# A change to a kernel

A Trainium2 kernel in raw Bass for eight cores. Each change is traced through the code before it is run; then its result is given, and at the end why.

## The inputs

From the reference program:

~~~python
D_MODEL = 1024
BATCH = 1
SEQ = 512
DEPTH = 1
N_META = 16
CHUNK = 64
PAD = CHUNK - N_META
M_HEADS = 4
R_HEADS = 4
HEAD_DIM = D_MODEL // (M_HEADS + R_HEADS)
M_WIDTH = M_HEADS * HEAD_DIM
R_WIDTH = R_HEADS * HEAD_DIM
MIX_WIDTH = M_WIDTH + R_WIDTH
PROJ_WIDTH = 4 * M_WIDTH + 4 * R_WIDTH + 2 * M_HEADS
PEER_HEADS = 8
PEER_KEYS = 128
PEER_EXPERTS = PEER_KEYS * PEER_KEYS
PEER_TOPK = 16
PEER_QDIM = 256
PEER_TOKEN_BLOCK = 256
ROPE_BASE = 10000.0
EPS = 1e-6
kernel_name = "hymba_mlstm_retnet_peer_block"
F32 = jnp.float32
_drawn_inputs = setup_inputs
def setup_inputs(seed: int = 0) -> dict:
    key = jax.random.key(seed)
    ks = jax.random.split(key, 16)
    nrm = jax.random.normal
    x = nrm(ks[0], (BATCH, SEQ, D_MODEL), F32)
    meta_tokens = nrm(ks[1], (N_META, D_MODEL), F32)
    norm1_w = 1.0 + 0.01 * nrm(ks[2], (DEPTH, D_MODEL), F32)
    w_in = nrm(ks[3], (DEPTH, D_MODEL, PROJ_WIDTH), F32) * D_MODEL ** -0.5
    i_bias = 0.1 * nrm(ks[4], (DEPTH, M_HEADS), F32)
    f_bias = jnp.linspace(3.0, 6.0, M_HEADS, dtype=F32)[None, :] + 0.01 * nrm(ks[5], (DEPTH, M_HEADS), F32)
    gate_bias = jnp.concatenate([i_bias, f_bias], axis=-1)
    m_norm_w = 1.0 + 0.01 * nrm(ks[6], (DEPTH, M_WIDTH), F32)
    r_norm_w = 1.0 + 0.01 * nrm(ks[7], (DEPTH, R_WIDTH), F32)
    w_out = nrm(ks[8], (DEPTH, MIX_WIDTH, D_MODEL), F32) * MIX_WIDTH ** -0.5
    norm2_w = 1.0 + 0.01 * nrm(ks[9], (DEPTH, D_MODEL), F32)
    peer_w_query = nrm(ks[10], (DEPTH, D_MODEL, PEER_HEADS * PEER_QDIM), F32) * D_MODEL ** -0.5
    peer_sub_keys = nrm(ks[11], (DEPTH, 2, PEER_KEYS, PEER_QDIM // 2), F32) * (PEER_QDIM // 2) ** -0.5
    peer_w_down = nrm(ks[12], (DEPTH, PEER_EXPERTS, D_MODEL), F32) * D_MODEL ** -0.5
    peer_w_up = nrm(ks[13], (DEPTH, PEER_EXPERTS, D_MODEL), F32) * PEER_HEADS ** -0.5
    final_norm_w = 1.0 + 0.01 * nrm(ks[14], (D_MODEL,), F32)
    return {"x": x, "meta_tokens": meta_tokens, "norm1_w": norm1_w, "w_in": w_in,
            "gate_bias": gate_bias, "m_norm_w": m_norm_w, "r_norm_w": r_norm_w, "w_out": w_out,
            "norm2_w": norm2_w, "peer_w_query": peer_w_query, "peer_sub_keys": peer_sub_keys,
            "peer_w_down": peer_w_down, "peer_w_up": peer_w_up, "final_norm_w": final_norm_w}
def setup_inputs(seed=0):
    import zlib
    import numpy as np
    out = dict(_drawn_inputs(seed))
    spreads = {}
    factors = {'m_norm_w': 23.843, 'r_norm_w': 41.726, 'norm2_w': 21.29, 'final_norm_w': 33.123}
    for name, (base, spread) in spreads.items():
        noise = np.random.default_rng([zlib.crc32(name.encode()), seed]).standard_normal(out[name].shape)
        drawn = base * np.exp(spread * noise) if base else spread * noise
        out[name] = __import__('jax').numpy.asarray(drawn.astype(out[name].dtype))
    for name, factor in factors.items():
        out[name] = (out[name] * factor).astype(out[name].dtype)
    return out
~~~

## The kernel

This version passes the check below. Parts that the changes do not touch are left out, as marked.

~~~python
import math
from contextlib import ExitStack
import concourse.bass as bass
from concourse import mybir
F32 = mybir.dt.float32
F32R = mybir.dt.float32r
F16 = mybir.dt.float16
BF16 = mybir.dt.bfloat16
U32 = mybir.dt.uint32
ALU = mybir.AluOpType
ACT = mybir.ActivationFunctionType
AX = mybir.AxisListType
CORES = 8
P = 128
D = 1024
KD = D // P
SEQ = 512
META = 16
PAD = 16
TOK = PAD + META + SEQ
NQ = SEQ // CORES
MH, RH = 4, 4
NH = MH + RH
HQ = MH * NQ
# ... lines 25 to 31 left out
SMALL = 32
ROWS = [SMALL, P, P, P, P]
KT = len(ROWS)
# ... lines 35 to 38 left out
FIRST_ROWS, SECOND_ROWS, THIRD_ROWS = (slice(n * SMALL, (n + 1) * SMALL) for n in range(3))
STACK = slice(0, 3 * SMALL)
BIG = slice(1, KT)
KHALF = TOK // 2
S_BANK = [4, 6]
U_BANK = [6, 2]
OWN_AT = 288
# ... lines 46 to 53 stand in the diff
G_FIRST = TOK // 2
RING = 8
B_Q = 0
B_KM = B_Q + KD + 1
B_KR_LAST = B_KM + MH
B_KR = [B_KM - 1] + list(range(B_KR_LAST, B_KR_LAST + RH - 1))
B_O = B_KR_LAST + RH - 1
B_V = B_O + KD
B_WO = B_V + NH
B_PQ = B_WO + NH
# ... lines 64 to 68 left out
C_END = C_PAST + NQ
GRING = 9
DRING = 4
# ... lines 72 to 91 stand in the diff
                      keys_in, consts_in, gate_consts, rope_in, ret_in, w_experts, out):
    ctx = ExitStack()
    with ctx:
        def sb(name, shape, dt=F32, scope=ctx):
            return scope.enter_context(nc.sbuf_tensor(name, shape, dt))
        def sem(name):
            return ctx.enter_context(nc.semaphore(name))
# ... lines 99 to 107 left out
        ident = sb("ident", [P, P])
# ... lines 109 to 111 left out
        own_rstd = sb("own_rstd", [P, 2])
# ... lines 113 to 119 left out
        wk_h, wk_l, gain2, h_res, h_gained, fgain, hg = share_place(
            "wk_place", [("wk_h", [P, 2, D], F32R), ("wk_l", [P, 2, D], F32R)],
            [(n, [P, D // 2], F32) for n in ("gain2", "h_res", "h_gained", "fgain")] + [("hg", [P, D], F32)])
        with ExitStack() as mixer_rows:
            xn_h = sb("xn_h", [P, KT, D], F32R, mixer_rows)
            with ExitStack() as region:
                x_cols = sb("x_cols", [P, KD, TOK], scope=region)
# ... lines 127 to 145 stand in the diff
        for i, slot in enumerate(PQ_SLOT):
# ... lines 147 to 153 stand in the diff
            [("gmask", [P, 2, TOPK, NQ], F32), ("diag", [P, DRING, NQ], F32), ("junk2", [P, D // 2], BF16),
             ("query_rows", [P, 2, 2 * P], F32), ("qx", [P, 2, 2 * P], F32), ("sc", [P, 2, 2, NKEY], F32)])
# ... lines 156 to 173 left out
        rope, xt2, y = share_place("rope_place", [("rope", [P, 2, TOK], F32)], [("xt2", [P, KD // 2, 2, NQ], F32), ("y", [P, NH, NQ], F32)])
        xq = sb("xq", [P, KD, NQ])
        ret = sb("ret", [P, 2, TOK])
        gb = sb("gb", [G_ROWS, 1])
# ... lines 178 to 189 left out
        ps = ctx.enter_context(nc.psum_tensor("ps", [P, 8, 512], F32))
        x_loaded = [sem(f"x_loaded{t}") for t in range(KT)]
# ... lines 192 to 194 left out
        first_loaded, wg_loaded, const_loaded, rope_loaded, ret_loaded, table_loaded = (
            sem(n) for n in ("first_loaded", "wg_loaded", "const_loaded", "rope_loaded", "ret_loaded", "table_loaded"))
# ... lines 197 to 199 left out
        q_rows_ready, q_tr = sem("q_rows_ready"), sem("q_tr")
        wv_loaded = [sem(f"wv_loaded{g}") for g in range(2)]
        w_used, k_hi, k_first, k_lo, k_done, k_turned = (sem(n) for n in ("w_used", "k_hi", "k_first", "k_lo", "k_done", "k_turned"))
        act_step, dve_step = sem("act_step"), sem("dve_step")
        nt_sum, nt_r, nt_rows, nt_hi, nt_lo, xq_ready, own_r_ready, xn_hi, xn_split = (
            sem(n) for n in ("nt_sum", "nt_r", "nt_rows", "nt_hi", "nt_lo", "xq_ready", "own_r_ready", "xn_hi", "xn_split"))
# ... lines 206 to 209 left out
        s_done, p_ready, p_turned, p_hi, p_lo, sr_done, pr_ready, pr_turned, pr_hi, pr_lo = (
            sem(n) for n in ("s_done", "p_ready", "p_turned", "p_hi", "p_lo", "sr_done", "pr_ready", "pr_turned", "pr_hi", "pr_lo"))
# ... lines 212 to 226 left out
        def tile_cols(t):
            return slice(T0[t], T0[t] + ROWS[t])
        def token_rstd(r, t):
            return rstd_rep[0:r, t, 0:1]
        def token_rstd_sq(r, t):
# ... lines 232 to 236 left out
        def pair(j):
            return slice(j * P, (j + 1) * P)
# ... lines 239 to 249 left out
        q_rows = hx[:, :, :].rearrange("p g n -> p (g n)")
        query_part = [ap[:, :, :].rearrange("p g n -> p (g n)") for ap in (hx, tmp, hsq, og)]
        def halves(ap):
# ... lines 253 to 260 stand in the diff
        def _(sp):
            def load_block(b):
                n = ring_use(b)
                if n >= RING:
                    before = RINGED[n - RING]
                    if before == B_KR[0]:
                        sp.wait_ge(k_first, 1)
                    elif before in B_KR:
                        sp.wait_ge(k_lo, B_KR.index(before))
                    else:
                        sp.wait_ge(w_used, blocks_used(before))
                sp.dma_start(raw[:, n % RING, :], w_blocks[b, :, :]).then_inc(w_loaded[n % RING], 16)
            def load_tokens(t):
                sp.dma_start(xf[0:ROWS[t], t, :], x_keys[tile_cols(t), :]).then_inc(x_loaded[t], 16)
            sp.dma_start(gain_col[:, :], gain1_in).then_inc(first_loaded, 16)
            for n in range(KD // 2):
# ... lines 277 to 294 stand in the diff
            for b in range(B_O, B_O + 3):
                load_block(b)
            sp.dma_start(head_gain[:, :, :], head_gain_in).then_inc(table_loaded, 16)
            sp.dma_start(keys_t[:, :, :], keys_in).then_inc(table_loaded, 16)
            for b in range(B_O + 3, B_V):
                load_block(b)
            sp.wait_ge(s_done, 2)
            for h in range(NH):
                sp.dma_start(wv[:, h, :], w_blocks[B_V + h, :, :]).then_inc(wv_loaded[h // MH], 16)
            sp.dma_start(h_res[:, :], x_own_in).then_inc(res_loaded, 16)
            sp.dma_start(gain2[:, :], gain2_in).then_inc(res_loaded, 16)
            sp.dma_start(fgain[:, :], final_gain).then_inc(res_loaded, 16)
            for b in range(B_WO, B_PQ):
                load_block(b)
            def load_queries(i):
                for n in range(4):
                    sp.dma_start(query_place(i)[:, n, :], w_blocks[B_PQ + 4 * i + n, :, :]).then_inc(pq_loaded[i], 16)
            sp.wait_ge(pa_done, KD // 2)
            load_queries(0)
            sp.wait_ge(w_used, blocks_used(B_V + MH - 1))
            load_queries(2)
            sp.wait_ge(pa_done, 2 * (KD // 2))
            load_queries(1)
            sp.wait_ge(w_used, blocks_used(B_WO - 1))
            load_queries(3)
            sp.wait_ge(f_dve, 1)
            sp.dma_start(out[:, 0:512], hg[0:NQ, 0:512]).then_inc(stored, 16)
            sp.wait_ge(stored, 32)
        @block.gpsimd
        def _(pool):
            def split_low(h):
                pool.wait_ge(k_hi, h + 1)
                nc.gpsimd.tensor_tensor(wk_l[:, h % 2, :], raw[:, ring_use(B_KR[h]) % RING, :], wk_h[:, h % 2, :].bitcast(F32),
                                        ALU.subtract).then_inc(k_lo, 1)
            nc.gpsimd.memset(ident[:, :], 1.0).then_inc(ident_ready, 1)
# ... lines 330 to 336 left out
            for n in range(PAIRS * TOPK):
# ... lines 338 to 342 left out
                if 2 * n == PQ_SLOT[1]:
                    pool.wait_ge(w_used, blocks_used(B_PQ + 7))
# ... lines 345 to 350 left out
        def _(act):
            own = [0]
            def link(ins):
                own[0] += 1
                ins.then_inc(act_step, 1)
                act.wait_ge(act_step, own[0])
            nc.scalar.preload_act_table_set("natural_log_exp_and_others")
            def high_cols(k):
# ... lines 359 to 362 left out
                nc.scalar.mul(xt_h[:, k, :], x_cols[:, k, :], gain_col[:, k:k + 1]).then_inc(nt_hi, 1)
            def token_sums(n):
                t = NORM_OF[n]
                r = ROWS[t]
                act.wait_ge(x_loaded[t], 16)
                if n >= 1:
                    act.wait_ge(nt_sum, n)
                nc.scalar.activation(junk[0:r, :], xf[0:r, t, :], ACT.Square, accum_out=sums[0:r, t:t + 1]).then_inc(nt_sum, 1)
            def token_rstds():
                act.wait_ge(nt_sum, KT)
                for r, ts in ((P, BIG), (SMALL, slice(0, 1))):
                    last = nc.scalar.activation(sums[0:r, ts], sums[0:r, ts], ACT.Ln, bias=EPS, scale=1.0 / D)
                link(last)
                for r, ts in ((P, BIG), (SMALL, slice(0, 1))):
                    count = ts.stop - ts.start
                    nc.scalar.activation(rstd_sq[0:r, ts], sums[0:r, ts], ACT.Exp, scale=-1.0).then_inc(nt_r, 1)
                    nc.scalar.activation(rstd_rep[0:r, ts, :], sums[0:r, ts].unsqueeze(2).broadcast_to([r, count, MH]), ACT.Exp, scale=-0.5).then_inc(nt_r, 1)
            def high_rows(n):
                t = NORM_OF[n]
                act.wait_ge(x_loaded[t], 16)
                if t == 0:
                    nc.scalar.copy(xn_h[SECOND_ROWS, t, :], xf[FIRST_ROWS, t, :])
                nc.scalar.copy(xn_h[0:ROWS[t], t, :], xf[0:ROWS[t], t, :]).then_inc(xn_hi, 1)
            def split_high(h):
                b = ring_use(B_KR[h])
                act.wait_ge(w_loaded[b % RING], 16 * (b // RING + 1))
                if h >= 2:
                    act.wait_ge(k_done, h - 1)
                nc.scalar.copy(wk_h[:, h % 2, :], raw[:, b % RING, :]).then_inc(k_hi, 1)
# ... lines 392 to 397 left out
                    act.wait_ge(wg_loaded, 16)
                    nc.scalar.copy(wg_split[:, :, 0, :], wg[:, :, :]).then_inc(wg_hi, 1)
# ... lines 400 to 417 stand in the diff
            for t in range(KT):
                bank, at = ROWS_AT[t]
                nc.scalar.copy(rstd_row[:, tile_cols(t)], ps[0:MH, bank, at:at + ROWS[t]])
            for dst, bank in ((slice(0, G_FIRST), 6), (slice(G_FIRST, TOK), 7)):
                for gate, row in ((gf, F_ROW), (gi, 0)):
# ... lines 423 to 436 stand in the diff
                act.wait_ge(qr_done, b + 1)
                nc.scalar.copy(query_part[b], ps[:, QP_BANK + b, :]).then_inc(qr_ready, 1)
            for b in range(4):
                high_qp(b)
            def decay(j):
                act.wait_ge(u_done, j + 1)
                nc.scalar.activation(halves(prob[:, j, :]), both(U_BANK[j]), ACT.Exp, bias=own_col[:, j:j + 1]).then_inc(d_exp, 1)
            act.wait_ge(u_done, 1)
            link(nc.scalar.copy(own_col[:, 0:2], ps[:, U_BANK[0] + 1, OWN_AT:OWN_AT + 2]))
# ... lines 446 to 458 stand in the diff
                for k in range(2 * b, 2 * b + 2):
                    ins = nc.scalar.mul(paT[:, g, k, :], ps[:, PX_BANKS[g][b], (k % 2) * HQ:(k % 2 + 1) * HQ], gain_col[:, k:k + 1])
                ins.then_inc(pa_ready, 1)
            def head_rstd(g):
                act.wait_ge(mean_ready, g + 1)
                for j in range(2):
                    last = nc.scalar.activation(hsq[:, g, pair(j)], hx[:, g, pair(j)], ACT.Square, bias=hstat[:, g, 1, j:j + 1],
                                                accum_out=hstat[:, g, 2, j:j + 1])
                link(last)
                link(nc.scalar.activation(hstat[:, g, 2, :], hstat[:, g, 2, :], ACT.Ln, bias=EPS, scale=1.0 / P))
                nc.scalar.activation(hstat[:, g, 3, :], hstat[:, g, 2, :], ACT.Exp, scale=-0.5).then_inc(hr_ready, 1)
# ... lines 470 to 482 stand in the diff
            head_rstd(0)
            read_weighted(1, 1)
# ... lines 485 to 489 left out
            def read_side(s):
                if s == 0:
                    act.wait_ge(side_done, 1)
                else:
                    act.wait_ge(w_used, blocks_used(B_PQ + 3))
# ... lines 495 to 498 left out
            def read_query(i):
                act.wait_ge(w_used, blocks_used(B_PQ + 4 * i + 3))
# ... lines 501 to 514 left out
            nc.scalar.activation(out_halves(junk2[:, :]), sums_of_both, ACT.Square, accum_out=sums[:, KT:KT + 1]).then_inc(h_squared, 1)
# ... lines 516 to 529 left out
            def expert_diagonal(i, k):
# ... lines 531 to 537 left out
                nc.scalar.mul(diag[:, n % DRING, :], gmask[:, i % 2, k, :], acts[:, i, k:k + 1]).then_inc(diag_ready, 1)
# ... lines 539 to 550 left out
            nc.scalar.activation(junk2[:, :], ps[:, 6, :], ACT.Square, accum_out=sums[:, KT + 2:KT + 3]).then_inc(y_squared, 1)
            act.wait_ge(y_summed, 1)
            link(nc.scalar.activation(sums[:, KT + 3:KT + 4], ps[:, 7, 0:1], ACT.Ln, bias=EPS, scale=1.0 / D))
            nc.scalar.activation(rstd[:, KT + 1:KT + 2], sums[:, KT + 3:KT + 4], ACT.Exp, scale=-0.5).then_inc(f_r, 1)
            act.wait_ge(f_dve, 1)
            nc.scalar.dma_start(out[:, 512:D], hg[NQ:P, 0:512]).then_inc(stored, 16)
        @block.vector
        def _(dve):
# ... lines 559 to 564 left out
            def link(ins):
                step(ins)
                behind()
            def low_cols(k):
                dve.wait_ge(nt_hi, k + 1)
                nc.vector.scalar_tensor_tensor(xt_l[:, k, :], x_cols[:, k, :], gain_col[:, k:k + 1], xt_h[:, k, :].bitcast(F32),
                                               ALU.mult, ALU.subtract).then_inc(nt_lo, 1)
            def low_tokens(n):
                t = NORM_OF[n]
                dve.wait_ge(xn_hi, n + 1)
                low_rows = xn_h[THIRD_ROWS, t, :] if t == 0 else xn_l[:, t, :]
                nc.vector.tensor_tensor(low_rows, xf[0:ROWS[t], t, :], xn_h[0:ROWS[t], t, :].bitcast(F32), ALU.subtract).then_inc(xn_split, 1)
            for k in range(KD):
                low_cols(k)
                if k == 1:
                    dve.wait_ge(wg_hi, 1)
                    nc.vector.tensor_tensor(wg_split[:, :, 1, :], wg[:, :, :], wg_split[:, :, 0, :].bitcast(F32), ALU.subtract).then_inc(wg_lo, 1)
            dve.wait_ge(k_hi, 1)
# ... lines 583 to 590 stand in the diff
                nc.vector.tensor_tensor(two_tiles(qp_l, b), ps[:, QP_BANK + b, :], two_tiles(qp_h, b).bitcast(F32), ALU.subtract).then_inc(qp_lo, 1)
            def turn_keys(h):
                slot = h % 2
                dve.wait_ge(k_done, h + 1)
                if h >= 2:
                    dve.wait_ge(sr_done, 1)
                src = ps[:, 2 * slot:2 * slot + 2, 0:KHALF]
                for a, b in ((high, low), (low, high)):
# ... lines 599 to 609 stand in the diff
            for dst, bank in ((slice(0, G_FIRST), 6), (slice(G_FIRST, TOK), 7)):
                for gate, row in ((gf, F_ROW), (gi, 0)):
                    part = slice(G_ROWS + row, G_ROWS + row + MH)
                    last = nc.vector.tensor_tensor(gate[:, dst], gate[:, dst], ps[part, bank, 0:dst.stop - dst.start], ALU.add)
            link(last)
            link(nc.vector.tensor_tensor(g_rows[:, 0:2, :], g_rows[:, 0:2, :], rstd_row.unsqueeze(1).broadcast_to([MH, 2, TOK]), ALU.mult))
# ... lines 616 to 628 stand in the diff
                                        rope[src, 1, OWN].unsqueeze(1).broadcast_to([P // 2, RH, NQ]), ALU.mult)
            link(nc.vector.tensor_tensor(per_head(qrot[:, :]), per_head(qT[:, 1, :]), rope[:, 0, OWN].unsqueeze(1).broadcast_to([P, RH, NQ]), ALU.mult))
            nc.vector.tensor_tensor(qrot[:, :], qrot[:, :], prob[:, 0, 0:HQ], ALU.add).then_inc(rot_ready, 1)
            past = consts[:, C_PAST:C_PAST + NQ]
            def weigh_memory(j):
                dve.wait_ge(d_exp, j + 1)
                link(nc.vector.tensor_tensor(prob[:, j, OWN], prob[:, j, OWN], past, ALU.mult))
                dve.wait_ge(s_done, j + 1)
                nc.vector.scalar_tensor_tensor(halves(prob[:, j, :]), both(S_BANK[j]), SCALE, halves(prob[:, j, :]), ALU.mult, ALU.mult,
                                               accum_out=hsum[:, j:j + 1]).then_inc(p_ready, 1)
# ... lines 639 to 652 stand in the diff
                for j in range(2):
                    values = ps[:, V_BANK[g], pair(j)]
                    scale, by = (rden[:, j:j + 1], og[:, 0, pair(j)]) if g == 0 else (1.0, consts[:, C_ONE:C_ONE + P])
                    last = nc.vector.scalar_tensor_tensor(hx[:, g, pair(j)], values, scale, by, ALU.mult, ALU.mult, accum_out=hstat[:, g, 0, j:j + 1])
                link(last)
                nc.vector.tensor_scalar(hstat[:, g, 1, :], hstat[:, g, 0, :], -1.0 / P, None, ALU.mult).then_inc(mean_ready, 1)
# ... lines 659 to 663 left out
            def head_outputs(g):
                dve.wait_ge(hr_ready, g + 1)
                behind()
                nc.vector.tensor_tensor(by_pair(tmp[:, g, :]), by_pair(tmp[:, g, :]), hstat[:, g, 3, :].unsqueeze(2).broadcast_to([P, 2, P]),
                                        ALU.mult).then_inc(yn_ready, 1)
            dve.wait_ge(ret_loaded, 16)
            weigh_retention(0)
# ... lines 671 to 676 stand in the diff
            dve.wait_ge(g_log, 1)
            nc.vector.tensor_tensor(gi, gi, rstd_row, ALU.add).then_inc(g_u, 1)
            turn_keys(3)
# ... lines 680 to 682 left out
            dve.wait_ge(floor_ready, 1)
            dve.wait_ge(p_ready, 2)
# ... lines 685 to 698 stand in the diff
            head_outputs(1)
            dve.wait_ge(res_loaded, 48)
            for half in range(2):
                if half == 0:
                    dve.wait_ge(out_first, 1)
                else:
                    dve.wait_ge(w_used, blocks_used(B_PQ - 1))
                cols = slice(half * 2 * P, (half + 1) * 2 * P)
                nc.vector.tensor_tensor(h_gained[:, cols], ps[:, OUT_BANK[half], 0:2 * P], gain2[:, cols], ALU.mult).then_inc(hg_ready, 1)
# ... lines 708 to 711 left out
            def route(i):
# ... lines 713 to 729 left out
                if i == 0:
                    nc.vector.tensor_tensor(eidx[:, 0, 0:1], topf[:, 0, 0:1], topf[:, 1, 0:1], ALU.add).then_inc(best_routed, 1)
# ... lines 732 to 750 left out
                nc.vector.tensor_tensor(dist[:, i, :], tv[:, :], tv[:, 0:1].broadcast_to([P, TOPK]), ALU.subtract).then_inc(dist_ready, 1)
                behind()
                experts(i, 1)
            def experts(i, half):
# ... lines 755 to 765 left out
                done = 1 if i == half == 0 else 0
                nc.vector.tensor_copy(eidx[:, i, half * TOP8 + done:(half + 1) * TOP8], sel[:, half, done:TOP8]).then_inc(routed, 1)
# ... lines 768 to 772 left out
            def gate_mask(i):
# ... lines 774 to 779 left out
                nc.vector.tensor_tensor(gmask[:, i % 2, :, :], consts[:, C_MASK:C_MASK + NQ].unsqueeze(1).broadcast_to(full),
                                        gates[:, i, :].unsqueeze(2).broadcast_to(full), ALU.mult).then_inc(gated, 1)
# ... lines 782 to 793 left out
            nc.vector.scalar_tensor_tensor(hg[:, 0:512], ps[:, 6, :], rstd[:, KT + 1:KT + 2], fgain[:, :], ALU.mult, ALU.mult).then_inc(f_dve, 1)
        @block.tensor
        def _(pe):
# ... lines 797 to 800 left out
            def block_of(b):
                n = ring_use(b)
                if B_V <= b < B_WO:
                    pe.wait_ge(wv_loaded[(b - B_V) // MH], 16 * MH)
                    return wv[:, b - B_V, :]
                if b >= B_PQ:
                    i, part = divmod(b - B_PQ, 4)
# ... lines 808 to 811 left out
            def own_columns_times(b0, bank, ks):
                for k in ks:
                    w = block_of(b0 + k)
                    for half in range(2):
                        ins = nc.tensor.matmul(column_tile(bank, half), xq[:, k, :], w[:, half * 512:(half + 1) * 512], start=k == 0, stop=k == KD - 1)
                    ins.then_inc(w_used, 1)
            pe.wait_ge(wg_lo, 1)
            for k in range(KD):
                pe.wait_ge(nt_lo, k + 1)
# ... lines 821 to 824 left out
            def retention_keys(h, cs=range(2)):
                pe.wait_ge(*((k_lo, h) if h else (k_first, 1)))
                if h >= 2:
                    pe.wait_ge(k_turned, h - 1)
                for c in cs:
                    cols = slice(c * KHALF, (c + 1) * KHALF)
                    for k in range(KD):
                        w = slice(k * P, (k + 1) * P)
                        ins = three(ps[:, 2 * (h % 2) + c, 0:KHALF], (wk_h[:, h % 2, w], wk_l[:, h % 2, w]), (xt_h[:, k, cols], xt_l[:, k, cols]),
                                    k == 0, k == KD - 1)
                if cs[-1] == 1:
# ... lines 836 to 841 stand in the diff
            for t in range(KT):
                r = ROWS[t]
                bank, at = ROWS_AT[t]
                nc.tensor.matmul(ps[0:MH, bank, at:at + r], rstd_rep[0:r, t, :], ident[0:r, 0:r], start=True, stop=True)
            bank, at = OWN_RSTD_AT
            last_half = slice(OWN0, OWN0 + NQ)
# ... lines 848 to 856 stand in the diff
                ins = nc.tensor.transpose(ps[:, QT_BANK, h * P:(h + 1) * P], q_rows[:, h * P:(h + 1) * P], ident[:, :])
            ins.then_inc(q_tr, 1)
            retention_keys(3, range(1, 2))
            def retention_scores(j):
                if j == 0:
                    pe.wait_ge(rot_ready, 1)
                else:
                    pe.wait_ge(k_turned, RH)
# ... lines 865 to 872 left out
            turned = [block_of(B_KM + h) for h in range(MH)]
            pe.wait_ge(q_ready, 1)
            for j in range(2):
                if j == 1:
                    pe.wait_ge(pr_ready, 1)
                for half in range(2):
                    for odd in range(2):
                        h = 2 * j + odd
                        ins = nc.tensor.matmul(column_tile(QP_BANK + 2 * j + half, odd), qT[:, 0, h * NQ:(h + 1) * NQ], turned[h][:, half * 512:(half + 1) * 512],
                                               start=True, stop=True)
# ... lines 883 to 890 stand in the diff
                    at = (k % 2) * HQ + j * P
                    part, in_part = query_part[2 * j + k // 4], slice(k % 4 * P, (k % 4 + 1) * P)
# ... lines 893 to 899 stand in the diff
                    for k in range(KD):
                        if j == c == 0 and k % 2 == 0:
                            pe.wait_ge(qp_lo, k // 2 + 1)
                        ins = three(ps[:, S_BANK[j] + c, 0:KHALF], (qp_h[:, k, pair(j)], qp_l[:, k, pair(j)]), (xt_h[:, k, cols], xt_l[:, k, cols]),
                                    k == 0, k == KD - 1)
                ins.then_inc(s_done, 1)
            def spread_gates(j):
                if j == 1:
                    pe.wait_ge(k_turned, RH)
                else:
                    pe.wait_ge(qp_lo, 4)
                    pe.wait_ge(g_u, 1)
                    for odd in range(2):
                        part = slice(odd * NQ, (odd + 1) * NQ)
                        for n in range(2):
                            at = OWN_AT + 2 * n
                            nc.tensor.matmul(ps[part, U_BANK[0] + 1, at:at + 2], own_rows[:, n, :], ident[0:MH, odd:MH:2], start=True, stop=True)
                at = TOK + 2 * j * P + NQ
# ... lines 918 to 942 stand in the diff
                        pe.wait_ge(*before[k])
                    w = slice(k * P, (k + 1) * P)
                    at = (k % 2) * HQ
                    out_ap = ps[:, PX_BANKS[g][k // 2], at:at + HQ]
                    nc.tensor.matmul(out_ap, xn_h[STACK, 0, w], p_h[STACK, 0, :], start=True, stop=False)
                    for t in range(1, KT):
# ... lines 949 to 951 left out
            def head_values(g):
# ... lines 953 to 961 left out
                ins.then_inc(w_used, MH)
            def turn_heads(g):
                pe.wait_ge(yn_ready, g + 1)
                for j in range(2):
                    ins = nc.tensor.transpose(ps[:, Y_BANK, g * HQ + j * P:g * HQ + (j + 1) * P], tmp[:, g, pair(j)], ident[:, :])
                ins.then_inc(y_tr, 1)
            def residual(bank):
# ... lines 969 to 980 stand in the diff
            weighted_tokens(1, pr_h, pr_l, range(2, KD))
            turn_heads(0)
            pe.wait_ge(res_loaded, 48)
            for group in range(2):
                for half in range(2):
                    nc.tensor.matmul(column_tile(OUT_BANK[group], half)[:, 0:2 * P], ident[:, half * NQ:(half + 1) * NQ],
                                     h_res[:, group * 2 * P:(group + 1) * 2 * P], start=True, stop=False)
            head_values(1)
            def out_rows(h, group):
# ... lines 990 to 993 left out
                if group == 1:
                    ins.then_inc(w_used, 1)
# ... lines 996 to 1014 left out
            def first_query(part, side, ks):
                pe.wait_ge(xt2_second if part else xt2_first, 1)
# ... lines 1017 to 1023 left out
            def turn_first(side):
                pe.wait_ge(query_read, side + 1)
                nc.tensor.transpose(turned_query(0, side), query_rows[:, 0, side * P:(side + 1) * P], ident[:, :]).then_inc(q_turned, 1)
            def expert_query(i):
                for part in range(2):
# ... lines 1029 to 1033 left out
                    ins.then_inc(w_used, 2)
            def turn_queries(i):
                pe.wait_ge(query_read, i + 2)
                for half in range(2):
                    nc.tensor.transpose(turned_query(i, half), query_rows[:, i % 2, half * P:(half + 1) * P], ident[:, :]).then_inc(q_turned, 1)
# ... lines 1039 to 1050 left out
            first_query(1, 1, all_k[2:]).then_inc(w_used, 4)
# ... lines 1052 to 1054 left out
            nc.tensor.matmul(ps[:, 7, 1:2], consts[:, C_MASK:C_MASK + 2 * NQ], sums[:, KT:KT + 1], start=True, stop=True).then_inc(h_summed, 1)
            for half in range(2):
                part = slice(half * NQ, (half + 1) * NQ)
                nc.tensor.matmul(ps[:, 1 - half, :], consts[part, C_MASK:C_MASK + 2 * NQ], h_gained[part, :], start=True, stop=True).then_inc(doubled, 1)
# ... lines 1059 to 1081 left out
            nc.tensor.matmul(ps[:, 7, 0:1], consts[:, C_MASK:C_MASK + 2 * NQ], sums[:, KT + 2:KT + 3], start=True, stop=True).then_inc(y_summed, 1)
def shape_constants(np):
# ... lines 1084 to 1091 left out
    ret = np.zeros((2, NQ, RH // 2, TOK), f32)
# ... lines 1093 to 1096 left out
    gate_consts, rope = [], []
# ... lines 1098 to 1109 left out
        rope.append(np.stack([np.cos(ang), sin], axis=1).astype(f32))
    return consts, ret.reshape(P, RH // 2, TOK), gate_consts, rope
def kernel(x, meta_tokens, norm1_w, w_in, gate_bias, m_norm_w, r_norm_w, w_out, norm2_w,
# ... lines 1113 to 1126 left out
    part = [w_in0[:, n * MH * P:(n + 1) * MH * P] for n in range(8)]
# ... lines 1128 to 1133 left out
    consts, ret, gate_consts, rope = shape_constants(np)
# ... lines 1135 to 1167 left out
~~~

## The check

Each version is built for the chip and then run in the instruction-level simulator with its race detector on. The run must end, and the outputs must be finite and agree with the reference within bounds. A version can fail by a data race, a semaphore race, a deadlock, NaN or inf, wrong values, a read of memory that it has not written, or a refusal by the build. The simulator fills memory that was never written with NaN and refuses most reads of bytes that still belong to an earlier tile.

## Change 1, to the kernel above

~~~diff
--- before.py
+++ after.py
@@ -46,8 +46,8 @@
 ROWS_AT = [(6, KHALF), (6, KHALF + SMALL), (7, KHALF), (5, 0), (5, P)]
 OWN_RSTD_AT = (5, 2 * P)
 R_BANK = [6, 4]
-TURN_BANK = 6
-TURN_SMALL = 4
+TURN_BANK = [6, 2]
+TURN_SMALL = [4, 5]
 NORM_OF = [KT - 1] + list(range(KT - 1))
 F_ROW = 32
 G_ROWS = 2 * F_ROW
@@ -72,20 +72,21 @@
 WARM_FROM = PH // 2 * TOPK - 8
 WARM_BANK = 5
 QP_BANK = 4
-PX_BANKS = [[2, 3, 0, 1], [5, 7, 6, 4]]
+PX_BANKS = [[1, 6, 7, 0], [2, 3, 4, 5]]
 O_BANK = 0
 Q_BANK = 4
 QT_BANK = 5
-V_BANK = [2, 1]
-Y_BANK = 3
+V_BANK = [6, 1]
+Y_BANK = 7
 OUT_BANK = [0, 2]
 FIRST_BANK = [4, 5]
-PQ_SLOT = [14, 10]
+PR_AT = 4 * D
+PQ_SLOT = [10, 14]
 def gather_at(i, k):
     return i * TOPK + k
 def blocks_used(b):
     return b + 1 if b < B_KM else b if b < B_KR_LAST else b + 1 - RH
-RINGED = [*B_KR[:3], *range(B_Q, B_Q + KD), B_KR[3], *range(B_KM, B_KM + MH), *range(B_O, B_V), *range(B_WO, B_PQ)]
+RINGED = [*B_KR[:3], *range(B_Q, B_Q + 4), B_KR[3], *range(B_Q + 4, B_Q + KD), *range(B_KM, B_KM + MH), *range(B_O, B_V), *range(B_WO, B_PQ)]
 def ring_use(b):
     return RINGED.index(b) if b in RINGED else None
 def mixer_peer_kernel(nc, x_keys, x_turned, x_own_in, w_blocks, w_gates, gate_bias, head_gain_in, gain1_in, gain2_in, final_gain,
@@ -127,19 +128,21 @@
             xn_l = sb("xn_l", [P, KT, D], F32R, mixer_rows)
             with ExitStack() as region:
                 xf = sb("xf", [P, KT, D], scope=region)
-                junk = sb("junk", [P, D], scope=region)
                 wg = sb("wg", [P, KD, G_ROWS], scope=region)
                 wg_split = sb("wg_split", [P, KD, 2, G_ROWS], F32R, region)
             with ExitStack() as region:
-                krot = sb("krot", [P, 2, TOK], scope=region)
-                pr_h = sb("pr_h", [P, KT, HQ], F32R, region)
-                pr_l = sb("pr_l", [P, KT, HQ], F32R, region)
-                kshift = sb("kshift", [P, 2, TOK], scope=region)
-                prob = sb("prob", [P, 2, TOK], scope=region)
                 with ExitStack() as inner:
                     g_rows = sb("g_rows", [MH, 5, TOK], scope=inner)
-                pm_h = sb("pm_h", [P, KT, HQ], F32R, region)
-                pm_l = sb("pm_l", [P, KT, HQ], F32R, region)
+                with ExitStack() as inner:
+                    pm_h = sb("pm_h", [P, KT, HQ], F32R, inner)
+                    pm_l = sb("pm_l", [P, KT, HQ], F32R, inner)
+                sb("behind_gates", [P, 5 * TOK], scope=region)
+                prob = sb("prob", [P, 2, TOK], scope=region)
+                sb("behind_prob", [P, PR_AT - 7 * TOK], scope=region)
+                pr_h = sb("pr_h", [P, KT, HQ], F32R, region)
+                krot = sb("krot", [P, 2, TOK], scope=region)
+                kshift = sb("kshift", [P, 2, TOK], scope=region)
+                pr_l = sb("pr_l", [P, KT, HQ], F32R, region)
         with ExitStack() as region:
             rows = sb("rows", [P, GRING, 2, D], scope=region)
         pq_early = []
@@ -147,7 +150,7 @@
             with ExitStack() as region:
                 sb(f"before_pq{i}", [P, slot, D], scope=region)
                 pq_early.append(sb(f"pq{i}", [P, 4, D], scope=region))
-        sb("row_place", [P, 2 * KT * D + max(4 * TOK + 5 * KT * HQ, 11 * TOK + 2 * KT * HQ, (KT + 2) * D + 3 * KD * G_ROWS)])
+        sb("row_place", [P, 2 * KT * D + max(PR_AT + 4 * TOK + 2 * KT * HQ, (KT + 2) * D + 3 * KD * G_ROWS)])
         qp_h, qp_l, paT, gmask, diag, junk2, query_rows, qx, sc = share_place(
             "qp_place", [("qp_h", [P, KD, HQ], F32R), ("qp_l", [P, KD, HQ], F32R)],
             [("paT", [P, 2, KD, HQ], F32)],
@@ -253,8 +256,11 @@
             return ap.rearrange("p (c n) -> p c n", c=2)
         def both(bank):
             return ps[:, bank:bank + 2, 0:KHALF]
-        turned_big = ps[:, TURN_BANK:TURN_BANK + 2, :].rearrange("p b (t n) -> p (b t) n", n=HQ)
-        turned_small = ps[FIRST_ROWS, TURN_SMALL, 0:HQ]
+        def turned_tile(g, t):
+            if t == 0:
+                return ps[FIRST_ROWS, TURN_SMALL[g], 0:HQ]
+            return ps[:, TURN_BANK[g] + (t - 1) // 2, (t - 1) % 2 * HQ:((t - 1) % 2 + 1) * HQ]
+        junk = x_cols[:, :, :].rearrange("p k t -> p (k t)")[:, 0:D]
         def two_tiles(ap, b):
             return ap[:, 2 * b:2 * b + 2, :].rearrange("p k n -> p (k n)")
         @block.sync
@@ -277,18 +283,18 @@
                 sp.dma_start(x_cols[:, 2 * n:2 * n + 2, :], x_turned[:, 2 * n:2 * n + 2, :]).then_inc(xt_loaded[n], 16)
                 if n == 0:
                     sp.dma_start(wg[:, :, :], w_gates).then_inc(wg_loaded, 16)
+                if n == 2:
+                    load_block(B_KR[0])
             sp.dma_start(gb[:, :], gate_bias).then_inc(gb_loaded, 16)
-            load_block(B_KR[0])
             load_block(B_KR[1])
+            sp.dma_start(rope[:, :, :], rope_in).then_inc(rope_loaded, 16)
+            load_block(B_KR[2])
             sp.dma_start(consts[:, :], consts_in).then_inc(const_loaded, 16)
             sp.dma_start(gconst[:, :], gate_consts).then_inc(const_loaded, 16)
             for t in NORM_OF:
                 load_tokens(t)
-            sp.dma_start(rope[:, :, :], rope_in).then_inc(rope_loaded, 16)
-            load_block(B_KR[2])
-            for b in range(B_Q, B_Q + KD):
+            for b in (*range(B_Q, B_Q + 4), B_KR[3], *range(B_Q + 4, B_Q + KD)):
                 load_block(b)
-            load_block(B_KR[3])
             sp.dma_start(ret[:, :, :], ret_in).then_inc(ret_loaded, 16)
             for b in range(B_KM, B_KM + MH):
                 load_block(b)
@@ -400,18 +406,18 @@
             split_high(0)
             split_high(1)
             token_sums(0)
+            high_rows(0)
             token_sums(1)
-            high_rows(0)
-            token_sums(2)
+            split_high(2)
             high_rows(1)
-            token_sums(3)
-            token_sums(4)
+            for n in range(2, KT):
+                token_sums(n)
+                high_rows(n)
             token_rstds()
-            for n in range(2, KT):
-                high_rows(n)
-            split_high(2)
+            split_high(3)
             gi, gf, gt, rstd_row = (g_rows[:, n, :] for n in (0, 1, 2, 4))
             act.wait_ge(nt_rows, 1)
+            act.wait_ge(xn_split, KT)
             bank, at = OWN_RSTD_AT
             nc.scalar.copy(own_rstd[:, 0:1], ps[:, bank, at:at + 1]).then_inc(own_r_ready, 1)
             nc.scalar.activation(own_rstd[:, 1:2], ps[:, bank, at:at + 1], ACT.Copy, scale=-1.0).then_inc(own_r_ready, 1)
@@ -423,14 +429,13 @@
                     part = slice(row, row + MH)
                     last = nc.scalar.copy(gate[:, dst], ps[part, bank, 0:dst.stop - dst.start])
             last.then_inc(g_hi, 1)
+            act.wait_ge(own_r_ready, 2)
+            act.wait_ge(w_used, KD)
+            nc.scalar.mul(q_rows, ps[:, Q_BANK, :], own_rstd[:, 0:1]).then_inc(q_rows_ready, 1)
             act.wait_ge(g_an, 1)
             link(nc.scalar.activation(gt, gt, ACT.Exp))
             nc.scalar.activation(gt, gt, ACT.Ln, bias=1.0).then_inc(g_ln, 1)
             nc.scalar.activation(rstd_row, rstd_row, ACT.Ln).then_inc(g_log, 1)
-            act.wait_ge(own_r_ready, 2)
-            act.wait_ge(w_used, KD)
-            nc.scalar.mul(q_rows, ps[:, Q_BANK, :], own_rstd[:, 0:1]).then_inc(q_rows_ready, 1)
-            split_high(3)
             act.wait_ge(q_tr, 1)
             nc.scalar.copy(qT[:, :, :].rearrange("p g (h q) -> p h g q", q=NQ), ps[:, QT_BANK, :].rearrange("p (h g q) -> p h g q", g=2, q=NQ)).then_inc(q_ready, 1)
             for b in range(4):
@@ -446,13 +451,12 @@
             nc.scalar.activation(own_col[:, 2:4], ps[:, U_BANK[0] + 1, OWN_AT + 2:OWN_AT + 4], ACT.Exp, scale=-1.0).then_inc(floor_ready, 1)
             decay(0)
             decay(1)
-            def high_probs(dst, turned, done, weight):
+            def high_probs(g, dst, turned, done, weight):
                 act.wait_ge(turned, 1)
                 for t in range(1, KT):
-                    ins = nc.scalar.mul(dst[:, t, :], turned_big[:, t - 1, :], weight(P, t))
-                ins.then_inc(done, 1)
+                    nc.scalar.mul(dst[:, t, :], turned_tile(g, t), weight(P, t)).then_inc(done, 1)
                 for part in (THIRD_ROWS, FIRST_ROWS):
-                    ins = nc.scalar.mul(dst[part, 0, :], turned_small, weight(SMALL, 0))
+                    ins = nc.scalar.mul(dst[part, 0, :], turned_tile(g, 0), weight(SMALL, 0))
                 ins.then_inc(done, 1)
             def read_weighted(g, b):
                 act.wait_ge(pa_done, 4 * g + b + 1)
@@ -470,13 +474,13 @@
             def read_heads(g):
                 act.wait_ge(y_tr, g + 1)
                 nc.scalar.copy(y[:, g * MH:(g + 1) * MH, :].rearrange("p h q -> p (h q)"), ps[:, Y_BANK, g * HQ:(g + 1) * HQ]).then_inc(y_ready, 1)
+            high_probs(0, pm_h, p_turned, p_hi, token_rstd)
             act.wait_ge(w_used, blocks_used(B_V - 1))
             nc.scalar.activation(og[:, :, :].rearrange("p g n -> p (g n)"), ps[:, O_BANK, :], ACT.Exp, scale=own_rstd[:, 1:2])
             nc.scalar.mul(tmp[:, 1, :], ps[:, O_BANK, HQ:2 * HQ], own_rstd[:, 0:1]).then_inc(o_ready, 1)
-            high_probs(pm_h, p_turned, p_hi, token_rstd)
+            high_probs(1, pr_h, pr_turned, pr_hi, token_rstd_sq)
             read_weighted(0, 0)
             read_weighted(0, 1)
-            high_probs(pr_h, pr_turned, pr_hi, token_rstd_sq)
             read_weighted(0, 2)
             read_weighted(0, 3)
             read_weighted(1, 0)
@@ -583,8 +587,6 @@
             nc.vector.tensor_tensor(wk_l[:, 0, :], raw[:, ring_use(B_KR[0]) % RING, :], wk_h[:, 0, :].bitcast(F32), ALU.subtract).then_inc(k_first, 1)
             dve.wait_ge(nt_lo, KD)
             nc.vector.tensor_tensor(xq[:, :, :], xt_h[:, :, OWN].bitcast(F32), xt_l[:, :, OWN].bitcast(F32), ALU.add).then_inc(xq_ready, 1)
-            for n in range(KT):
-                low_tokens(n)
             low, high = slice(0, P // 2), slice(P // 2, P)
             def low_qp(b):
                 dve.wait_ge(qp_hi, b + 1)
@@ -599,11 +601,15 @@
                     nc.vector.tensor_tensor(halves(kshift[b, slot, :]), src[a], halves(rope[a, 1, :]), ALU.mult)
                 link(nc.vector.tensor_tensor(halves(krot[:, slot, :]), src, halves(rope[:, 0, :]), ALU.mult))
                 nc.vector.tensor_tensor(krot[:, slot, :], krot[:, slot, :], kshift[:, slot, :], ALU.add).then_inc(k_turned, 1)
+            dve.wait_ge(rope_loaded, 16)
+            turn_keys(0)
+            for n in range(3):
+                low_tokens(n)
+            turn_keys(1)
+            for n in range(3, KT):
+                low_tokens(n)
             gi, gf, gt, one, rstd_row = (g_rows[:, n, :] for n in range(5))
             live = gconst[:, 0:TOK]
-            dve.wait_ge(rope_loaded, 16)
-            dve.wait_ge(xn_split, KT)
-            turn_keys(0)
             dve.wait_ge(g_hi, 1)
             dve.wait_ge(gb_loaded, 16)
             dve.wait_ge(const_loaded, 32)
@@ -616,13 +622,10 @@
             link(nc.vector.tensor_scalar(gf, gf, gb[F_ROW:F_ROW + MH, :], None, ALU.add))
             nc.vector.scalar_tensor_tensor(gt, gf, -1.0, gf, ALU.mult, ALU.min).then_inc(g_an, 1)
             link(nc.vector.memset(one, 1.0))
-            turn_keys(1)
             dve.wait_ge(g_ln, 1)
             link(nc.vector.scalar_tensor_tensor(gf, gf, 0.0, gt, ALU.min, ALU.subtract))
             link(nc.vector.tensor_tensor(gf, gf, live, ALU.mult))
             link(nc.vector.tensor_tensor_scan(gt, one, gf, 0.0, ALU.mult, ALU.add))
-            link(nc.vector.scalar_tensor_tensor(gi, gi, gb[0:MH, :], gt, ALU.add, ALU.subtract))
-            link(nc.vector.tensor_tensor(gi, gi, live, ALU.mult))
             dve.wait_ge(q_ready, 1)
             for src, dst in ((high, low), (low, high)):
                 nc.vector.tensor_tensor(per_head(prob[dst, 0, 0:HQ]), per_head(qT[src, 1, :]),
@@ -639,14 +642,13 @@
             def weigh_retention(j):
                 dve.wait_ge(sr_done, j + 1)
                 nc.vector.scalar_tensor_tensor(halves(ret[:, j, :]), both(R_BANK[j]), SCALE, halves(ret[:, j, :]), ALU.mult, ALU.mult).then_inc(pr_ready, 1)
-            def low_probs(dst_h, dst_l, done_h, done_l, weight):
-                dve.wait_ge(done_h, 1)
+            def low_probs(g, dst_h, dst_l, done_h, done_l, weight):
                 for t in range(1, KT):
-                    ins = nc.vector.scalar_tensor_tensor(dst_l[:, t, :], turned_big[:, t - 1, :], weight(P, t), dst_h[:, t, :].bitcast(F32),
-                                                         ALU.mult, ALU.subtract)
-                ins.then_inc(done_l, 1)
-                dve.wait_ge(done_h, 2)
-                nc.vector.scalar_tensor_tensor(dst_h[SECOND_ROWS, 0, :], turned_small, weight(SMALL, 0), dst_h[FIRST_ROWS, 0, :].bitcast(F32),
+                    dve.wait_ge(done_h, t)
+                    nc.vector.scalar_tensor_tensor(dst_l[:, t, :], turned_tile(g, t), weight(P, t), dst_h[:, t, :].bitcast(F32),
+                                                   ALU.mult, ALU.subtract).then_inc(done_l, 1)
+                dve.wait_ge(done_h, KT)
+                nc.vector.scalar_tensor_tensor(dst_h[SECOND_ROWS, 0, :], turned_tile(g, 0), weight(SMALL, 0), dst_h[FIRST_ROWS, 0, :].bitcast(F32),
                                                ALU.mult, ALU.subtract).then_inc(done_l, 1)
             def head_sums(g):
                 dve.wait_ge(w_used, blocks_used(B_V + MH * (g + 1) - 1))
@@ -671,6 +673,8 @@
             turn_keys(2)
             for b in range(4):
                 low_qp(b)
+            link(nc.vector.scalar_tensor_tensor(gi, gi, gb[0:MH, :], gt, ALU.add, ALU.subtract))
+            link(nc.vector.tensor_tensor(gi, gi, live, ALU.mult))
             link(nc.vector.tensor_tensor_scan(gf, one, gi, 0.0, ALU.mult, ALU.max))
             nc.vector.tensor_scalar(own_rows[:, 0, :], gf[:, OWN], -1.0, None, ALU.mult)
             nc.vector.tensor_tensor(own_rows[:, 1, :], gf[:, OWN], gt[:, OWN], ALU.add)
@@ -685,14 +689,14 @@
             link(nc.vector.scalar_tensor_tensor(hden[:, :], hsum[:, :], -1.0, hsum[:, :], ALU.mult, ALU.max))
             link(nc.vector.tensor_tensor(hden[:, :], hden[:, :], own_col[:, 2:4], ALU.max))
             link(nc.vector.reciprocal(rden[:, :], hden[:, :]))
-            low_probs(pm_h, pm_l, p_hi, p_lo, token_rstd)
+            low_probs(0, pm_h, pm_l, p_hi, p_lo, token_rstd)
             dve.wait_ge(table_loaded, 32)
             dve.wait_ge(o_ready, 1)
             link(nc.vector.tensor_scalar(og[:, :, :], og[:, :, :], 1.0, None, ALU.add))
             link(nc.vector.reciprocal(og[:, :, :], og[:, :, :]))
             link(nc.vector.tensor_tensor(og[:, 1, :], og[:, 1, :], tmp[:, 1, :], ALU.mult))
             link(nc.vector.tensor_tensor(og[:, 1, :], og[:, 1, :], head_gain[:, 1, :], ALU.mult))
-            low_probs(pr_h, pr_l, pr_hi, pr_lo, token_rstd_sq)
+            low_probs(1, pr_h, pr_l, pr_hi, pr_lo, token_rstd_sq)
             head_sums(0)
             head_outputs(0)
             head_sums(1)
@@ -836,6 +840,7 @@
                     ins.then_inc(k_done, 1)
             retention_keys(0)
             retention_keys(1)
+            retention_keys(2)
             pe.wait_ge(ident_ready, 3)
             pe.wait_ge(nt_r, 4)
             pe.wait_ge(const_loaded, 32)
@@ -848,9 +853,7 @@
             nc.tensor.matmul(ps[:, bank, at:at + 1], consts[last_half, C_MASK:C_MASK + 2 * NQ], rstd_rep[last_half, KT - 1, 0:1],
                              start=True, stop=True).then_inc(nt_rows, 1)
             pe.wait_ge(xq_ready, 1)
-            own_columns_times(B_Q, Q_BANK, range(0, 4))
-            retention_keys(2)
-            own_columns_times(B_Q, Q_BANK, range(4, KD))
+            own_columns_times(B_Q, Q_BANK, range(KD))
             retention_keys(3, range(0, 1))
             pe.wait_ge(q_rows_ready, 1)
             for h in range(MH):
@@ -883,8 +886,6 @@
                     ins.then_inc(qr_done, 1)
             pe.wait_ge(qr_done, 4)
             pe.sem_inc(w_used, MH)
-            pe.wait_ge(k_turned, 3)
-            own_columns_times(B_O, O_BANK, range(0, 2))
             pe.wait_ge(qr_ready, 4)
             for k in range(KD):
                 for j in range(2):
@@ -893,7 +894,8 @@
                     ins = nc.tensor.transpose(ps[:, QP_BANK + k // 2, at:at + P], part[:, in_part], ident[:, :])
                 if k % 2 == 1:
                     ins.then_inc(qp_done, 1)
-            own_columns_times(B_O, O_BANK, range(2, 3))
+            pe.wait_ge(k_turned, 3)
+            own_columns_times(B_O, O_BANK, range(0, 3))
             def memory_scores(j):
                 for c in range(2):
                     cols = slice(c * KHALF, (c + 1) * KHALF)
@@ -918,25 +920,27 @@
                 for c in range(2):
                     ins = nc.tensor.matmul(ps[:, U_BANK[j] + c, 0:KHALF], gconst[:, at:at + P], g_rows[:, 0, c * KHALF:(c + 1) * KHALF], start=True, stop=True)
                 ins.then_inc(u_done, 1)
-            def turn_probs(rows_of, turned_done):
-                for t in range(KT):
+            def turn_probs(g, rows_of, turned_done):
+                for t in (*range(1, KT), 0):
                     for j in range(2):
-                        out_ap = turned_small[:, pair(j)] if t == 0 else turned_big[:, t - 1, pair(j)]
-                        ins = nc.tensor.transpose(out_ap, rows_of[:, j, tile_cols(t)], ident[:, :])
+                        ins = nc.tensor.transpose(turned_tile(g, t)[:, pair(j)], rows_of[:, j, tile_cols(t)], ident[:, :])
                 ins.then_inc(turned_done, 1)
             pe.wait_ge(const_loaded, 32)
             memory_scores(0)
             spread_gates(0)
-            own_columns_times(B_O, O_BANK, range(3, 5))
+            own_columns_times(B_O, O_BANK, range(3, 4))
+            spread_gates(1)
+            own_columns_times(B_O, O_BANK, range(4, 5))
             pe.wait_ge(d_exp, 1)
             memory_scores(1)
-            spread_gates(1)
             pe.wait_ge(p_ready, 1)
             retention_scores(1)
-            own_columns_times(B_O, O_BANK, range(5, KD))
+            own_columns_times(B_O, O_BANK, range(5, 6))
             pe.wait_ge(p_ready, 2)
             pe.wait_ge(pr_ready, 2)
-            turn_probs(prob, p_turned)
+            turn_probs(0, prob, p_turned)
+            turn_probs(1, ret, pr_turned)
+            own_columns_times(B_O, O_BANK, range(6, KD))
             def weighted_tokens(g, p_h, p_l, ks, before={}):
                 for k in ks:
                     if k in before:
@@ -969,12 +973,11 @@
                 for half in range(2):
                     nc.tensor.matmul(column_tile(bank, half), ident[:, half * NQ:(half + 1) * NQ], h_res[:, :], start=True, stop=False)
             pe.wait_ge(xn_split, KT)
-            pe.wait_ge(p_lo, 2)
+            pe.wait_ge(p_lo, KT)
             weighted_tokens(0, pm_h, pm_l, range(KD // 2))
-            turn_probs(ret, pr_turned)
             pe.wait_ge(o_ready, 1)
             weighted_tokens(0, pm_h, pm_l, range(KD // 2, KD))
-            pe.wait_ge(pr_lo, 2)
+            pe.wait_ge(pr_lo, KT)
             weighted_tokens(1, pr_h, pr_l, range(2))
             pe.wait_ge(o_ready, 1)
             head_values(0)
~~~

### Trace

1. Hunks in order.
- TURN_BANK, TURN_SMALL become lists: group 0 uses banks 6, 7 and 4, group 1 uses 2, 3 and 5.
- PX_BANKS, V_BANK, Y_BANK, PR_AT=4096, PQ_SLOT swapped; RINGED puts B_KR[3] after four Q blocks.
- `junk` loses its own buffer; the region after xn_l is laid out anew: g_rows, pm over g_rows, prob, pr_h, krot, kshift, pr_l. `row_place` is resized.
- `turned_tile(g, t)` replaces `turned_big`; `junk` becomes the first D elements of x_cols.
- SP load order: B_KR[0] earlier, rope and B_KR[2] earlier, B_KR[3] among the Q blocks.
- ACT: token_sums, high_rows and split_high reordered; a wait on xn_split; q_rows moved earlier; high_probs increments per tile; the group 1 call is earlier.
- DVE: turn_keys(0), turn_keys(1) and low_tokens interleaved; gi work later; low_probs waits per tile.
- PE: retention_keys(2) earlier, O blocks moved, turn_probs(1) directly after turn_probs(0), waits p_lo and pr_lo at KT.

2. Ring. RINGED uses: KR0..KR2 = 0..2, Q0..Q3 = 3..6, KR3 = 7, Q4..Q7 = 8..11. SP issues Q0..Q3, KR3, Q4..Q7, which matches. Use 8 waits `k_first` 1, use 9 waits k_lo 1, use 10 waits k_lo 2, use 11 waits for Q0 by w_used. The first three come from the key splits, which need no Q block. This closes.

3. Is there a cycle through the key work? PE retention_keys(2) waits k_lo 2 and k_turned 1. split_high(2) on ACT waits k_done 1, given by retention_keys(0). turn_keys(0) waits k_done 1 and rope. split_high(3) waits k_done 2. ACT then waits xn_split 5. DVE reaches low_tokens(4) after turn_keys(1), which needs k_done 2. The row matmuls need nt_r 4, incremented before split_high(3). No cycle appears.

4. Layout in fp32 elements: xn_h 0..5120, x_cols 5120..9472, xn_l 5120..10240, xf 10240..15360, wg to 15872, wg_split to 16896. g_rows is 10240..12960, pm_h and pm_l 10240..12800, prob 12960..14048, pr_h 14336..15616, krot 15616..16704, kshift to 17792, pr_l to 19072. The new maximum is 4096+2176+2560 = 8832, ending at 19072. The old one was 8704, so growth is 512 bytes; the total cannot be formed.

5. Does krot, written by turn_keys(0) before xf is finished, strike live bytes? It starts above xf's end of 15360 and covers wg and wg_split. DVE waited `wg_hi`, and k_done 1 follows the PE gate matmuls in PE order; matmuls complete in program order, as the Trainium skill says under "TensorE: Matmul & The Clock Gate". g_rows lies over xf, but ACT writes it only after `act.wait_ge(xn_split, KT)`. pm over g_rows is written after p_turned, later than the last spread_gates. All close.

6. `junk` is x_cols[0:1024], which is all of k=0 (0..543) and columns 0..479 of k=1. Later it covers xn_l[:, 0, :], which is unused because t=0 puts its low part in `xn_h[THIRD_ROWS, t, :]`. That side is safe. The readers of x_cols on another engine are the DVE low_cols: `scalar_tensor_tensor(xt_l[:, k, :], x_cols[:, k, :], ...).then_inc(nt_lo, 1)`.
Is DVE's low_cols(0) or low_cols(1) read finished before ACT's token_sums(0) writes junk? token_sums(0) has t=4 and waits `x_loaded[4]` 16; n=0 skips the nt_sum wait. Before it, split_high(0) and split_high(1) wait only w_loaded, since `h >= 2` is false. The SP lines from x_cols through load_tokens carry no wait, so x_loaded[4] brings nothing from DVE. The first ACT wait with DVE behind it is split_high(2), through k_done 1 and PE's nt_lo waits; it stands after token_sums(0) and token_sums(1). nt_lo is waited by PE and DVE in the printed code, not by ACT. Parts of high_cols and of its loop are left out; the printed lines give no order. The old junk had its own buffer and needed none. Finding: ACT write against DVE read with nothing ordering them.

7. PSUM for the scores. spread_gates(1) writes 2, 3 after k_turned 4. memory_scores(1) writes 6, 7 after d_exp 1, and the own_col copy precedes decay(0). retention_scores(1) writes 4, 5 after p_ready 1. turn_probs(0) in 6, 7, 4 and turn_probs(1) in 2, 3, 5 follow p_ready 2 and pr_ready 2, which cover S1, U1 and R1. These close.

8. ACT high_probs(0): `nc.scalar.mul(dst[:, t, :], turned_tile(g, t), ...).then_inc(done, 1)` for t=1..4. t=1 and t=2 both lie in bank 6, t=3 and t=4 both in bank 7. DVE low_probs waits `done_h, t` and reads tile t from the same bank. Does anything keep DVE's read of t=1 (bank 6, p_hi 1) apart from ACT's read of t=2 (bank 6)? ACT waits for nothing between the two muls, and DVE needs only 1. Both cover all 128 partitions. The Trainium skill, under "PSUM — Partial Sum Buffer", says ScalarE and VectorE reads of one bank and quadrant at once collide, disjoint columns included. The old form raised done only after t=4, then ACT moved to bank 4 while DVE read 6 and 7. Group 1 repeats this in banks 2 and 3. Finding: a second unordered pair, a bank conflict.

9. Counts: done reaches 4 for the big tiles and 5 for the small one, equal to KT. done_l is 4+1 = 5, and PE waits KT. These agree.

10. Weighted banks. Group 0 writes 1, 6, 7, 0: 6 and 7 are free after p_lo 5, 0 after o_ready. Group 1 writes 2..5 after pr_lo 5. OUT_BANK[1]=2 is written after turn_heads(0), whose yn_ready comes from head_rstd(0), behind read_weighted(1, 0) on ACT's FIFO. Y_BANK 7 is likewise behind read_weighted(0, 2).

11. Query places: pq0 is 10240..14336, over pm and prob, loaded after pa_done 4. pq1 is 14336..18432, over pr, krot and kshift, loaded after pa_done 8. Gathers from n=7 wait for B_PQ+7. Gathers 5 and 6 over pq0 need routed indices of pair 0, which appear to depend on query 0; those lines are left out.

12. Weighing. The deadlock and count suspicions close. Two unordered pairs remain: the junk write over x_cols against DVE's low_cols reads, met first, and the ACT/DVE reads of one PSUM bank in high_probs and low_probs. Values would mostly come out right, so the race detector is the expected reporter. The forecast is a data race; a hidden nt_lo wait would remove the first pair, and it would not touch the second.

Verdict before the run: it fails with a data race (chance of passing: 9 in 100).

### Result

The version failed with a data race.

~~~text
RaceCondition: Single-core race (core 0)
WRITE(x_cols) without proper synchronization with prior op READ(x_cols) which is DVE instruction #1, but this WRITE is only synchronized with DVE instructions through #0.
Prior Instruction I-994 : DVE TensorScalarPtr wait:S[nt_hi]>=1 out=[dt.float32r@xt_l_set:[[4352, 128], [1, 544]]] in=[dt.float32@x_cols_set:[[4352, 128], [1, 544]], dt.float32@gain_col_set:[[8, 128], [1, 1]], dt.float32@xt_h_set:[[4352, 128], [1, 544]]] op0=AluOpType.mult reverse0=False op1=AluOpType.subtract reverse1=False apply_transpose=False is_tensor_scalar_addr=False is_scalar_tensor_tensor=True is_tensor_tensor_scan=False negate_second_output=False  update:S[nt_lo]++1
Current Instruction I-454 : ACT Activation wait:S[x_loaded4]>=16 out=[dt.float32@x_cols_set:[[4352, 128], [1, 1024]], dt.float32@sums_set+4:[[16, 128], [1, 1]]] in=[dt.float32@xf_set+4096:[[5120, 128], [1, 1024]], 0, 1, 0] func=ActivationFunctionType.Square  update:S[nt_sum]++1
~~~

## Trying a fix

Trace step 6 found this fault. I-454 is `token_sums(0)` on ACT, waiting only for `x_loaded4`; I-994 is `low_cols(0)` on DVE, which raises `nt_lo`. DVE #1 is that read. As `junk` reaches k=1, ACT needs `nt_lo` 2. Step 8's bank overlap is mended with it.

~~~diff
--- before.py
+++ after.py
@@ -406,4 +406,5 @@
             split_high(0)
             split_high(1)
+            act.wait_ge(nt_lo, 2)
             token_sums(0)
             high_rows(0)
@@ -645,5 +646,5 @@
             def low_probs(g, dst_h, dst_l, done_h, done_l, weight):
                 for t in range(1, KT):
-                    dve.wait_ge(done_h, t)
+                    dve.wait_ge(done_h, t + t % 2)
                     nc.vector.scalar_tensor_tensor(dst_l[:, t, :], turned_tile(g, t), weight(P, t), dst_h[:, t, :].bitcast(F32),
                                                    ALU.mult, ALU.subtract).then_inc(done_l, 1)
~~~

`nt_lo` 2 ends both DVE reads under `junk`, and program order carries the wait to later sums. DVE needs only `nt_hi` 2, likely raised before this wait, so no cycle should form. The counts 2, 2, 4, 4 stay within `done_h`, and DVE enters a bank only after ACT has read both its tiles. No space changes. The main risk is a hidden second race in the new layout or among the moved banks and left-out gather lines. Chance of passing: 77 in 100.

The patched version failed with a data race.

~~~text
PsumBankConflict: PSUM bank conflict (core 0): PE WRITE(ps) and the earlier Activation READ(ps) both use PSUM bank 6, partitions 0-31, and nothing orders them: the earlier instruction is Activation instruction #76 and engine PE is only synchronized with Activation instructions through #74. Two engines may not access one 2048-byte PSUM bank within the same 32-partition quadrant at the same time, reads included and whether or not their bytes overlap (here partitions 0-127 on Activation and 0-63 on PE): the bank is one single-ported RAM per partition and the hardware does not arbitrate. On trn2 the NEFF runs to completion and NRT reports TRAINIUM_NC_ERROR_TYPE_PSUM_COLLISION (NRT_EXEC_COMPLETED_WITH_ERR, code 1004), a colliding read can return corrupted data and a colliding Activation or DVE write is mostly dropped; measured for every pairing of a PE write, an Activation read or write and a DVE read or write in one block, clean across quadrants and across banks. Order the two with a semaphore wait, or put them on different banks. (neuron-cc's scheduler fences such pairs, in a pass conco
~~~

### A second try, on top of the first

The first fault is gone; another one that it hid now shows. ACT #76 is likely the k=3 read of `read_weighted(0, 1)`: the count ends `read_weighted(0, 0)` at #74, if each left-out `high_qp` issues one instruction. It reads bank 6, `PX_BANKS[0][1]`, on partitions 0-127. The PE write on 0-63 is likely the first matmul of `head_values(0)`, in `V_BANK[0]`, also 6, held only by `pa_ready` 1. Before the change `V_BANK[0]` and `PX_BANKS[0][0]` were both 2, so `pa_ready` 1 covered the bank; the new 6 belongs to part 1. A repair that keeps these banks must place both reads of part 1 before that write. A wait for `pa_ready` 2 before `head_values(0)` does so and keeps the new bank plan. `V_BANK[1]`, 1, is read in part 0, earlier still.

~~~diff
--- before.py
+++ after.py
@@ -982,4 +982,5 @@
             weighted_tokens(1, pr_h, pr_l, range(2))
             pe.wait_ge(o_ready, 1)
+            pe.wait_ge(pa_ready, 2)
             head_values(0)
             weighted_tokens(1, pr_h, pr_l, range(2, KD))
~~~

`pa_ready` 2 comes with the k=3 read, after the k=2 read in ACT order, so both reads of bank 6 end before PE writes there. ACT needs `pa_done` 2 and `pr_turned`, both raised by PE earlier, so no cycle forms. No count or space changes. A third fault may still hide behind this one: another moved bank in left-out lines, the reuse of `Y_BANK` 7, or the gathers into the swapped `PQ_SLOT` places. Chance of passing: 77 in 100.

The patched version passed the check.

The run confirms both repairs together, not on a chip. `act.wait_ge(nt_lo, 2)` covers the two x_cols columns under `junk`; the bank waits close the read pair of step 8, a hunk no run tested alone. `pa_ready` 2 orders bank 6; that `head_values(0)` is the writer rests on left-out lines. Given up: DVE's work on the first tile of each bank while ACT reads the second, and likely early `head_values(0)` matmuls beside `read_weighted(0, 1)`.

## Why change 1 failed

Before the change `junk` had its own buffer, so its first write needed no order against DVE's reads of `x_cols`. The Trainium skill's overview gives the rule: engines run independently and are ordered only through semaphores. A chip has the same unprotected pair and could get a wrong `xt_l` whenever DVE lags.

The second fault falls under the skill's page "PSUM — Partial Sum Buffer": a TensorE write and a ScalarE read may not meet in one bank and quadrant, whether or not their bytes overlap. What protected the lines before was that the values of group 0 reused the bank of the first weighted part, whose reads end first. The new lists put them in the bank of the second part, so a wait for the first no longer covers it; that wait and the write itself stand in left-out lines. Where the two accesses meet, a chip reports a collision, and the read can return wrong data.

The trace in hindsight. The forecast was right, and step 6 decided it. Its doubt about hidden parts of `high_cols` is settled by the message. Step 8's pair was not reported, since the run stopped earlier; the patched version does not have it, and whether the checker would have flagged it is not run. Step 12 counts two unordered pairs, but the second run showed another. Step 10 goes through the weighted banks, `OUT_BANK` and `Y_BANK` and leaves out `V_BANK`, where that pair likely arises. Step 11 leaves gathers 5 and 6 on left-out lines; the passing run reported nothing there. Step 12's "mostly come out right" is a guess.

To carry over. When a scratch output loses its own buffer and is placed over an input, list every engine that reads the bytes under it and find, for the first write, a wait or a chain of waits that covers the last of those reads. When PSUM banks are renumbered, do the same for each bank in every list that names it.
